# A change to a kernel

A Trainium2 kernel in raw Bass. Each change is traced through the code before it is run; then its result is given, and at the end why.

## The inputs

From the reference program:

~~~python
D_MODEL = 1024
BATCH = 1
SEQ = 128
DEPTH = 2
DEC_BATCH = 1
DEC_SEQ = 256
PAST_LEN = 128
GRID_W = 64
N_BRANCH = 4
BRANCH_W = D_MODEL // 4
POOL_GROUPS = 4
POOL_GC = BRANCH_W // POOL_GROUPS
POOL_WINDOWS = (2, 4, 8, 16)
DA_HEADS = 4
DA_HD = BRANCH_W // DA_HEADS
DA_D = DA_HD // 2
FT_GROUPS = 4
FT_GC = BRANCH_W // FT_GROUPS
MLA_HEADS = 4
MLA_NOPE = 64
MLA_ROPE = 32
MLA_V = 64
MLA_QK = MLA_NOPE + MLA_ROPE
Q_LORA = 192
KV_LORA = 128
FFN_HIDDEN = 2816
CONV_W = 3
ROPE_BASE = 10000.0
EPS = 1e-6
Q_BLOCK = 128
GATE_COLS = N_BRANCH * D_MODEL
POOL_COLS = BRANCH_W
DA_COLS = 3 * DA_HEADS * DA_HD
FT_COLS = BRANCH_W
MLA_COLS = Q_LORA + KV_LORA + MLA_ROPE
IN_COLS = GATE_COLS + POOL_COLS + DA_COLS + FT_COLS + MLA_COLS
IN_SPLITS = [GATE_COLS, GATE_COLS + POOL_COLS, GATE_COLS + POOL_COLS + DA_COLS,
             GATE_COLS + POOL_COLS + DA_COLS + FT_COLS]
kernel_name = 'hybrid_diffusion_prefix_trunk_step'
~~~

## The kernel

This version passes the check below. Parts that the changes do not touch are left out, as marked.

~~~python
# ... lines 1 to 3 stand in the diff
from concourse import mybir
F32 = mybir.dt.float32
F32R = mybir.dt.float32r
ACT = mybir.ActivationFunctionType
ALU = mybir.AluOpType
AX = mybir.AxisListType.X
P = 128
D = 1024
KD = D // P
DEPTH = 2
CTX, LAT, PAST = 128, 256, 128
L0 = CTX
TOK = CTX + LAT
GRID_W = 64
HEADS = 4
HD = 64
DAD = 32
QKW = 96
NOPE, ROPE, VW = 64, 32, 64
QL, KVL = 192, 128
FFN = 2816
FB = FFN // P
EPS = 1e-6
WINDOWS = (2, 4, 8, 16)
UNIT = KD * P
SLOTS = 4
U_MIX, U_GATE, U_BR, U_OUT, U_UP, U_DN = 13, 32, 8, 8, 2 * FB, 3 * KD
G0 = U_MIX
B0 = G0 + U_GATE
O0 = B0 + U_BR
P0 = O0 + U_OUT
D0 = P0 + U_UP
UNITS = D0 + U_DN
SKIP = 7
ADA = 48
HEAD = 16
# ... lines 40 to 62 stand in the diff
SINGLE = (16, 17)
UQ_BANK, UK_BANK = (3, 2, 6, 7), (2, 6, 7, 4)
FOURIER_BANK, POOL_BANK = (5, 2, 6), (3, 7)
STEPS = 24
MIX = ["xa0", "xa1", "q0", "q1", "k0", "k1", "xc0", "xc1", "v0", "v1", "cq", "ckv", "cqr"]
PJ = {n: i for i, n in enumerate(("xa0", "xa1", "xc0", "xc1", "q0", "q1", "k0", "k1", "cq", "ckv", "cqr"))}
SPLIT_ORDER = (0, 1, 4, 5, 2, 3, 6, 7)
SQUARES = 5
BRANCH = [(d, n) for d in range(2) for n in range(3)] + [(0, 3), (1, 3)] + [(d, n) for d in range(2, KD) for n in range(4)]
BRANCH_BANK = [(0, 1, 3, 6, 2, 4, 5)[use % 7] for use in range(len(BRANCH))]
OUT_BANK = (2, 5, 4, 0)
SUM_BANK = (4, 3)
GATED = 4
MERGED_AT = [BRANCH.index((d, 3)) + 1 for d in range(KD)]
HEAD_PARAMS = 8 + 8 + ADA
PCOL, _n = {}, 0
for _name, _w in (("g1", 8), ("g2", 8), ("b_ada", ADA), ("conv_w", 3 * 2 * FB), ("conv_b", 2 * FB),
                  ("pool_scale", 2), ("qn", 1), ("kn", 1), ("subln", 1), ("one_minus_init", 1),
                  ("lam_init", 1), ("lam", 4 * DAD), ("qa_a", 1), ("qa_b", 1), ("kvn", 1),
                  ("mqn", 1), ("mkn", 1), ("w_uq_a", HEADS * QKW), ("w_uq_b", HEADS * QKW),
                  ("w_ukv", HEADS * (NOPE + VW)), ("pool_w", 2 * P)):
    PCOL[_name] = (_n, _n + _w)
    _n += _w
PW = _n
SQUARED = ("q0", "q1", "k0", "k1", "cq", "ckv", "cqr")
CCOL = {n: (i * P, (i + 1) * P) for i, n in enumerate(("ones", "ident", "ones32", "ones64"))}
# ... lines 89 to 97 left out
HALF_C, HALF_L = CTX // 2 + 1, LAT // 2 + 1
# ... lines 99 to 116 left out
def program(nc, stream, start_w, ada_w, ada_rows, start_ada, params, caches, consts, time_consts, x_in, cond,
            y_out, k_out, v_out, ckv_out, krope_out):
    ctx = ExitStack()
    with ctx:
        def tile(name, width, offset, dt=F32, parts=P):
            offset = -(-offset // 32) * 32
            return nc.alloc_sbuf_tensor_at(name, [parts, width], dt, offset=offset), offset + 4 * width
# ... lines 124 to 128 left out
        x_t, o = tile("x", KD * TOK, o)
        ahi_t, o = tile("act_hi", KD * TOK, o, F32R)
        late_t, _ = tile("gated_late", KD * TOK, o)
        alo_at = -(-o // 32) * 32
        alo_t, o = tile("act_lo", KD * TOK, o, F32R)
        raw, whi, wlo = [], [], []
        for s in range(SLOTS):
            wlo.append(tile(f"w_lo{s}", UNIT, o, F32R)[0])
            t, o = tile(f"w_raw{s}", UNIT, o)
            raw.append(t)
            t, o = tile(f"w_hi{s}", UNIT, o, F32R)
            whi.append(t)
        ada, ada_at = [], o
        for s in range(2):
            t, o = tile(f"ada{s}", UNIT, o)
            ada.append(t)
        par, o = tile("params", PW, o)
        cn, o = tile("consts", CW, o)
        ca, o = tile("cached", HC, o)
        wide_t, o = tile("wide", KD * TOK, o)
        mod_t, o = tile("mod", ADA * 2, o)
        sc1_t, o = tile("scale1", 2 * KD, o)
        sc2_t, o = tile("scale2", 2 * KD, o)
        cond_t, o = tile("cond", 2 * KD, o)
# ... lines 153 to 159 stand in the diff
        tc, o = tile("time_consts", TW, tail)
        wa_t, o = tile("window_a", 2 * PADDED, o)
        wb_t, o = tile("window_b", 2 * PADDED, o)
        rs_at = -(-max(o, top + 7 * 4 * SKIP * P) // 32) * 32
        o = rs_at
        rs_t, o = tile("rstd", 4 * (TOK + PAST), o)
        z_t, o = tile("pool_z", 3 * 2 * P, o)
        fa_t, o = tile("fourier_a", 3 * 4 * P, o)
        prep_end = o
        gate_b, o = tile("gates_b", (U_GATE - PREP_GATES) * TOK, tail)
        o = max(o, prep_end)
        first_at = o
        br_t, o = tile("branch", 8 * TOK, o)
        val_at = o
        val_t, o = tile("val", 3 * HEADS * HD, o)
        vm_t, o = tile("mla_val", 4 * HEADS * VW, o)
        att = o
        pj_t, o = tile("proj", len(PJ) * TOK, att)
        qm_t, o = tile("mla_q", HEADS * TOK, o)
        km_t, o = tile("mla_k", HEADS * TOK, o)
        kmp_t, o = tile("mla_k_past", HEADS * PAST, o)
        lamp_t = tile("lam_prod", 2 * DAD, o)[0]
        pt_t, o = tile("probs_t", 384, o)
        rt_t, rt_end = tile("rope_tmp", 2 * LAT, nc.sbuf_usable_end - 4 * 2 * LAT - 32)
        assert o <= rt_end - 4 * 2 * LAT and rt_end <= nc.sbuf_usable_end, (o, nc.sbuf_usable_end)
        brh_t, o = tile("branch_hi", 6 * TOK, att, F32R)
        brl_t, _ = tile("branch_lo", 8 * TOK, first_at, F32R)
        mhi_t, o = tile("merged_hi", KD * TOK, o, F32R)
        mlo_t, o = tile("merged_lo", KD * TOK, o, F32R)
        ms_t, ms_end = tile("merge_sum", 4 * TOK, val_at)
        assert ms_end <= att
        assert o <= nc.sbuf_usable_end, (o, nc.sbuf_usable_end)
        ghi_t, o = tile("mlp_hi", FB * TOK, top, F32R)
        glo_t, o = tile("mlp_lo", FB * TOK, o, F32R)
        heada_t, heada_end = tile("ada_head_a", (KD - HOLE_LOW) * UNIT, o)
# ... lines 195 to 201 stand in the diff
        start_raw, start_hi, start_lo = [], [], []
        o, free = top, []
        for end in (rs_at, val_at):
            while o + 4 * SKIP * P <= end:
                free.append(o)
                o += 4 * SKIP * P
            o = rs_at + 4 * TOK
        for j in range(KD):
            start_raw.append(tile(f"start_raw{j}", SKIP * P, free[2 * j])[0])
            start_lo.append(tile(f"start_lo{j}", SKIP * P, free[2 * j], F32R)[0])
            start_hi.append(tile(f"start_hi{j}", SKIP * P, free[2 * j + 1], F32R)[0])
        start_ada_buf = [tile("start_ada0", 2 * UNIT, ada_at)[0]]
        o = rt_end - 4 * 2 * LAT - 4 * 2 * UNIT * (START_ADA - 1)
        assert o >= val_at
        for n in range(1, START_ADA):
            t, o = tile(f"start_ada{n}", 2 * UNIT, o)
            start_ada_buf.append(t)
        assert o <= rt_end - 4 * 2 * LAT
        late = blocks(late_t)
        x, ahi, alo, wide = blocks(x_t), blocks(ahi_t), blocks(alo_t), blocks(wide_t)
        mhi, mlo, br, pj = blocks(mhi_t), blocks(mlo_t), blocks(br_t), blocks(pj_t)
        brl, brh = blocks(brl_t), blocks(brh_t)
        ghi, glo = blocks(ghi_t), blocks(glo_t)
# ... lines 225 to 234 left out
        branch_hi = [brh[:, SPLIT_ORDER.index(b)] if b < 6 else ahi[:, b] for b in range(8)]
        branch_bank = [BRANCH_BANK[BRANCH.index((d, n))] for d in range(KD) for n in range(4)]
# ... lines 237 to 253 left out
        def pc(name, a=0, b=None, p0=0, p1=P):
            lo, hi = PCOL[name]
# ... lines 256 to 275 left out
        rows_read, spread_stored, spread_loaded = sem("rows_read"), sem("spread_stored"), sem("spread_loaded")
# ... lines 277 to 310 left out
        br_hi, br_lo = sem("branch_hi"), sem("branch_lo")
        br_done, gated_ready, merged_ready, mrg_hi, mrg_lo = (
            sem(n) for n in ("branch_done", "gated_ready", "merged_ready", "merged_hi", "merged_lo"))
        x1_ready, x2_ready = sem("x1_ready"), sem("x2_ready")
        tap1, conv_g, conv_v, mlp_tanh, mlp_full, mlp_hi, mlp_lo = (
            sem(n) for n in ("tap1", "conv_gate", "conv_val", "mlp_tanh", "mlp_full", "mlp_hi", "mlp_lo"))
        FROM = 1
        block = ctx.enter_context(nc.Block())
        @block.sync
        def _(sp):
            def load_ada(n):
                c = RING[n]
                sp.wait_ge(ada_done, max(RING[n - 2] + 1, HEAD) if n >= 2 else HEAD)
                sp.dma_start(ada[n % 2][:, :], ada_w[c - HEAD:c - HEAD + 1, :, :].rearrange("a p n -> (a p) n")).then_inc(ada_loaded[n % 2], 16)
            def load_norm_ada(l, n):
                c = NORM_ADA[l] + n
                sp.dma_start(norm_ada[n][:, :], ada_w[c - HEAD:c - HEAD + 1, :, :].rearrange("a p n -> (a p) n")
                             ).then_inc(norm_ada_loaded[n // 4], 16)
            def load_hole_ada(n):
                c = HOLE_ADA + n
                sp.dma_start(hole[n], ada_w[c - HEAD:c - HEAD + 1, :, :].rearrange("a p n -> (a p) n")
                             ).then_inc(hole_ada_loaded[n // 4], 16)
            def load_rows(b):
# ... lines 334 to 340 stand in the diff
                c0, c1 = h * KD // 2 * TOK, (h + 1) * KD // 2 * TOK
                sp.dma_start(x_t[:, c0:c1], x_in[:, c0:c1]).then_inc(x_loaded[h], 16)
            sp.dma_start(par[:, 0:HEAD_PARAMS], params[0:1, :, 0:HEAD_PARAMS].rearrange("a p n -> (a p) n")
                         ).then_inc(head_par_loaded, 16)
            for j in range(KD):
                if j >= START_ADA:
                    sp.wait_ge(ada_done, 2 * (j - START_ADA + 1))
                sp.dma_start(start_ada_buf[j % START_ADA][:, :], start_ada[j:j + 1, :, :].rearrange("a p n -> (a p) n")
                             ).then_inc(start_ada_loaded[j % START_ADA], 16)
                sp.dma_start(start_raw[j][:, :], start_w[j:j + 1, :, :].rearrange("a p n -> (a p) n")
                             ).then_inc(start_w_loaded[j], 16)
            for l in range(DEPTH):
                def load_unit(u, i=0):
                    n = l * UNITS + i * SLOTS + u - SKIP
                    if n >= SLOTS:
                        sp.wait_ge(unit_done, FROM + SKIP + n - SLOTS + 1)
                    sp.dma_start(raw[n % SLOTS][:, :],
                                 stream[n:n + 1, :, :].rearrange("a p n -> (a p) n")
                                 ).then_inc(raw_loaded[n % SLOTS], 16)
                def load_params(c0, c1, done):
                    sp.dma_start(par[:, c0:c1], params[l:l + 1, :, c0:c1].rearrange("a p n -> (a p) n")).then_inc(done, 16)
                if l == 0:
                    for u in range(SKIP, SKIP + SLOTS):
                        load_unit(u)
                load_params(HEAD_PARAMS, PW, par_loaded)
                sp.dma_start(ca[:, :], caches[l:l + 1, :, :].rearrange("a p n -> (a p) n")).then_inc(par_loaded, 16)
# ... lines 367 to 377 stand in the diff
                        for t in range(2):
                            sp.dma_start(cond_rows[t, :, :].rearrange("k p -> p k"), conds[:, :, t]).then_inc(spread_stored, 16)
                sp.dma_start(tc[:, :], time_consts).then_inc(tc_loaded, 16)
                first_step = G0 + PREP_GATES
                for u in range(SLOTS if l else SKIP + SLOTS, first_step + SLOTS):
                    load_unit(u)
                    if l == 0 and u - SLOTS in MIX_ADA:
# ... lines 385 to 391 stand in the diff
                            load_ada(ring)
                            ring += 1
                    load_unit(first_step + SLOTS + i)
                for u in range(first_step + SLOTS + STEPS, O0 + SLOTS):
                    load_unit(u)
                sp.wait_ge(gated_ready, FROM + (l + 1) * KD * 4)
                for n in range(4):
                    load_norm_ada(l, n)
                for u in range(O0 + SLOTS, P0 + SLOTS):
                    load_unit(u)
                    if u - O0 - SLOTS in (1, 2, 3, 4):
# ... lines 403 to 419 stand in the diff
                                     ).then_inc(head_par_loaded, 16)
                if l < DEPTH - 1:
                    for n, u in enumerate(range(D0 + SLOTS, UNITS + SLOTS)):
                        load_unit(u)
                        if n == 1:
# ... lines 425 to 432 stand in the diff
            for k0, k1 in ((0, 6), (6, 7), (7, 8)):
                sp.wait_ge(x2_ready, FROM + (DEPTH - 1) * KD + k1)
                sp.dma_start(y_out[:, k0 * TOK:k1 * TOK], x_t[:, k0 * TOK:k1 * TOK]).then_inc(y_stored, 16)
            sp.wait_ge(y_stored, 48)
            sp.wait_ge(stored, 16 * 4 * DEPTH)
        @block.gpsimd
        def _(pool):
            nc.gpsimd.memset(small[:, 0:1], EPS).then_inc(eps_ready, 1)
            own = Links(pool, pool_own)
            for l in range(DEPTH):
                def sum_squares(n):
                    at = (l * 2 + n - 1) * SQUARES
                    pool.wait_ge(sq_ready, at + 2)
                    own(nc.gpsimd.tensor_tensor(wide[:, 0:2, :], wide[:, 0:2, :], wide[:, 2:4, :], ALU.add))
                    pool.wait_ge(sq_ready, at + 3)
                    own(nc.gpsimd.tensor_tensor(wide[:, 4, :], wide[:, 4, :], wide[:, 5, :], ALU.add))
                    own.wait(1)
                    own(nc.gpsimd.tensor_tensor(wide[:, 0, :], wide[:, 0, :], wide[:, 1, :], ALU.add))
                    own.wait()
                    nc.gpsimd.tensor_tensor(wide[:, 0, :], wide[:, 0, :], wide[:, 4, :], ALU.add).then_inc(sq_summed, 1)
                if l > 0:
                    sum_squares(0)
                G, pieces = nc.gpsimd, ((PAD, 0, CTX), (2 * PAD + CTX, L0, LAT))
# ... lines 456 to 476 left out
                for rows, w in ((dn, win_b), (up, win_a)):
                    for c, t, n in pieces:
                        own(G.tensor_tensor(w[rows, :, c:c + n], w[rows, :, c:c + n], counts[rows, :, t:t + n], ALU.mult))
# ... lines 480 to 490 left out
                for i, (rows, w) in enumerate(((dn, win_b), (up, win_a))):
                    for c, t, n in pieces:
                        G.tensor_tensor(zz[rows, 0:2, t:t + n], w[rows, :, c:c + n], src[rows, :, t:t + n], ALU.subtract
# ... lines 494 to 496 left out
                for b in range(2):
                    pool.wait_ge(fourier_read, l * 2 + b + 1)
                    even, odd, out = waves[b][:, 0, :], waves[b][:, 1, :], br[:, 4 + b, :]
                    for c, t, n in ((0, 0, CTX), (HALF_C, L0, LAT)):
# ... lines 501 to 515 left out
        def _(act):
# ... lines 517 to 532 left out
            for l in range(DEPTH):
# ... lines 534 to 575 left out
                for u in range(U_MIX):
# ... lines 577 to 585 left out
                    if name in PJ:
                        rows = QKW if name == "cqr" else P
                        b = u if u < (3 if l else SKIP) else u % 2
                        A(pj[0:rows, PJ[name], :], bank[b][0:rows, 0:TOK], ACT.Copy).then_inc(mix_out, 1)
# ... lines 590 to 593 left out
                    if name in SQUARED:
                        i, rows = SQUARED.index(name), NOPE if name == "cqr" else P
                        act.wait_ge(mix_out, l * U_MIX + u + 1)
                        A(wide[0:rows, i, :], pj[0:rows, PJ[name], :], ACT.Square).then_inc(psq, 1)
# ... lines 598 to 720 left out
                for i in range(FB // 2):
                    for j in range(2):
                        u = P0 + 2 * j
                        p = l * FB + i * 2 + j
# ... lines 725 to 727 left out
                        act.wait_ge(mlp_lo, FROM + l * FB + i * 2 + j)
                        for m in range(2):
                            col = i * 4 + 2 * j + m
                            A(f[:, m, :], bank[2 * j + m][:, 0:TOK], ACT.Identity,
                              scale=pc("conv_w", 2 * FB + col, 2 * FB + col + 1),
# ... lines 733 to 754 left out
        def _(dve):
# ... lines 756 to 779 left out
            for l in range(DEPTH):
# ... lines 781 to 787 left out
                def modulation(at, q):
                    b, c0 = mod_bank(at, q)
                    k0, t0 = 8 * CHUNK[q], LAT if q == 4 else 0
                    dve.wait_ge(ada_done, ADA_AT[at, q, KD - 1] + 1)
                    own.wait()
                    V.transpose(rt_t[:, t0:t0 + KD * STRIP], bank[b][:, c0:c0 + KD * STRIP]).then_inc(mod_read, 1)
                    dve.wait_ge(mod_read, FROM + READ_AT[at, q] + 1)
                    ins = V.tensor_tensor(mod[:, k0:k0 + KD, :], turned_mod[:, t0 // STRIP:t0 // STRIP + KD, 0:2],
                                          pc("b_ada", k0, k0 + KD).unsqueeze(2).to_broadcast([P, KD, 2]), ALU.add)
                    if q == 5:
                        ins.then_inc(gate2_ready, 1)
                    else:
                        own(ins)
                def row_products(o0, o1):
                    for o in range(o0, o1):
                        b, t = o // 2, o % 2
                        q, e = ROWS[b]
                        if o == 0:
                            dve.wait_ge(spread_loaded, 32)
                        if t == 0:
                            dve.wait_ge(rows_loaded[b % 2], 16 * (b // 2 + 1))
                        at = 8 * CHUNK[q] + e
                        if o > 0:
                            dve.wait_ge(rows_read, o)
                        V.scalar_tensor_tensor(prod_t[:, :], ada[b % 2][:, :], 1.0, spread[:, t, :], ALU.mult, ALU.mult,
# ... lines 813 to 819 stand in the diff
                        ins.then_inc(shift_ready, 1)
                    else:
                        own(ins)
                def scales(out, k0, gain):
                    own.wait()
                    own(V.scalar_tensor_tensor(out, mod[:, k0:k0 + KD, :], 1.0,
                                               pc(gain).unsqueeze(2).to_broadcast([P, KD, 2]), ALU.add, ALU.mult))
                def norm(n):
                    scale, shift = (sc1, mod[:, 0:8, :]) if n == 0 else (sc2, mod[:, 24:32, :])
                    own.wait()
                    dve.wait_ge(rstd_ready, l * 2 + n + 1)
                    for k in range(KD + 1):
                        if k < KD:
                            for a, b, c in RANGES:
                                ins = V.scalar_tensor_tensor(wide[:, k, a:b], x[:, k, a:b], scale[:, k, c:c + 1],
                                                             rsn[:, a:b], ALU.mult, ALU.mult)
                            ins.then_inc(norm_full, 1)
                        if k == 1 and n == 0 and l > 0:
                            dve.wait_ge(ada_done, HOLE_ADA + HOLE_LOW)
                        if k >= 1:
                            dve.wait_ge(norm_hi, (l * 2 + n) * KD + k)
                            for a, b, c in RANGES:
                                ins = V.scalar_tensor_tensor(alo[:, k - 1, a:b], wide[:, k - 1, a:b], shift[:, k - 1, c:c + 1],
# ... lines 843 to 848 left out
                def start_norm(j):
# ... lines 850 to 859 left out
                    V.tensor_tensor(mod[:, j:2 * KD:KD, :], turned_block[:, :, 0:2],
                                    pc("b_ada", 0, 2 * KD)[:, j:2 * KD:KD].unsqueeze(2).to_broadcast([P, 2, 2]), ALU.add
# ... lines 862 to 883 left out
                else:
                    dve.wait_ge(shift_ready, l)
                    norm(0)
                    modulation(l, 3)
# ... lines 888 to 899 left out
                for u in range(1 if l else SKIP + 1, U_MIX):
# ... lines 901 to 903 left out
                    if u == U_MIX - 2:
                        for i, (name, gain) in enumerate((("q0", "qn"), ("q1", "qn"), ("k0", "kn"), ("k1", "kn"))):
# ... lines 906 to 908 left out
                    if u == U_MIX - 1:
                        for i, (n0, n1) in enumerate((("q0", "q1"), ("k0", "k1"))):
# ... lines 911 to 916 left out
                            own(V.tensor_tensor(tmp, tmp, cc("sin").unsqueeze(1).to_broadcast([P, 2, LAT]), ALU.mult))
                            own(V.tensor_tensor(xs, xs, cc("cos").unsqueeze(1).to_broadcast([P, 2, LAT]), ALU.mult))
                            own.wait()
                            V.tensor_tensor(xs, xs, tmp, ALU.add).then_inc(da_roped, 1)
                if l == 0:
                    dve.wait_ge(da_roped, FROM + 2)
                    modulation(0, 2)
# ... lines 924 to 955 left out
                def rope(i):
# ... lines 957 to 966 left out
                    own(V.tensor_tensor(tmp, tmp, cc("sin", NOPE, QKW).unsqueeze(1).to_broadcast([ROPE, 2, LAT]), ALU.mult))
                    own(V.tensor_tensor(xs, xs, cc("cos", NOPE, QKW).unsqueeze(1).to_broadcast([ROPE, 2, LAT]), ALU.mult))
# ... lines 969 to 1001 left out
                for i in range(STEPS):
# ... lines 1003 to 1036 left out
                    if i in MOD_STEP[l]:
                        dve.wait_ge(mla_roped, FROM + (l + 1) * 4)
                        modulation(l, MOD_STEP[l][i])
# ... lines 1040 to 1052 left out
                    else:
                        dve.wait_ge(unit_done, FROM + l * UNITS + B0 + d + 1)
                    if d >= GATED:
                        dve.wait_ge(merged_ready, l * KD + d - GATED + 1)
                    V.scalar_tensor_tensor(gated[d % GATED][:, n, :], gates[n * KD + d], 1.0,
                                           bank[branch_bank[4 * d + n]][:, 0:TOK],
                                           ALU.add, ALU.mult).then_inc(gated_ready, 1)
                    if n == 3 and 1 <= d < KD - 1:
                        split(B0 + d + 2)
                        if d == KD - 2:
                            split(O0 + 1)
                        if 2 <= d < KD - 2:
                            merged_low(d - 2)
                split(O0 + 2)
                for d in range(KD - 4, KD):
                    merged_low(d)
                def residual(d, b, gate0, done):
                    for a, e, c in RANGES:
                        ins = V.scalar_tensor_tensor(x[:, d, a:e], bank[b][:, a:e], mod[:, gate0 + d, c:c + 1], x[:, d, a:e],
                                                     ALU.mult, ALU.add)
                    ins.then_inc(done, 1)
                for d in range(KD):
                    dve.wait_ge(unit_done, FROM + l * UNITS + O0 + d + 1)
                    residual(d, OUT_BANK[d % 4], 16, x1_ready)
# ... lines 1077 to 1083 stand in the diff
                modulation(l, 5)
                for i in range(FB // 2):
                    for j in range(2):
                        u = P0 + 2 * j
                        p = l * FB + i * 2 + j
                        f = ftmp[:, j]
                        split(u + 3, i)
                        for m in range(2):
                            dve.wait_ge(tap1, 2 * p + m + 1)
                            b = bank[2 * j + m]
                            col = i * 4 + 2 * j + m
                            before, behind = pc("conv_w", col, col + 1), pc("conv_w", 4 * FB + col, 4 * FB + col + 1)
                            for a, e, _ in RANGES:
                                own(V.scalar_tensor_tensor(f[:, m, a + 1:e], b[:, a:e - 1], before, f[:, m, a + 1:e],
                                                           ALU.mult, ALU.add))
                            own.wait()
                            for a, e, _ in RANGES:
                                ins = V.scalar_tensor_tensor(f[:, m, a:e - 1], b[:, a + 1:e], behind, f[:, m, a:e - 1],
                                                             ALU.mult, ALU.add)
                            ins.then_inc((conv_g, conv_v)[m], 1)
                        dve.wait_ge(mlp_tanh, p + 1)
                        own(V.scalar_tensor_tensor(f[:, 2, :], f[:, 2, :], 1.0, f[:, 0, :], ALU.add, ALU.mult))
                        own.wait()
                        dve.wait_ge(conv_v, FROM + p + 2)
                        V.scalar_tensor_tensor(f[:, 3, :], f[:, 2, :], 0.5, f[:, 1, :], ALU.mult, ALU.mult).then_inc(mlp_full, 1)
                        split(u + 4, i)
                        dve.wait_ge(mlp_hi, p + 1)
# ... lines 1111 to 1131 stand in the diff
                    dve.wait_ge(unit_done, FROM + l * UNITS + D0 + 3 * d + 3)
                    residual(d, d % 4, 40, x2_ready)
# ... lines 1134 to 1139 stand in the diff
            T = nc.tensor
            def modulate(w, c):
                at, q, k = ADA_ORDER[c]
                b, c0 = mod_bank(at, q)
                n = 2 * P
                for strip in range(4):
                    p0 = STRIP * strip
                    ins = T.matmul(bank[b][p0:p0 + STRIP, c0:c0 + n], conds[:, k, :], w[:, strip * n:(strip + 1) * n],
                                   start=k == 0, stop=k == KD - 1)
                ins.then_inc(ada_done, 1)
            def ring_ada(c0, c1):
                for c in range(c0, c1):
                    at, q, k = ADA_ORDER[c]
                    n = RING.index(c)
                    if k == 0:
                        pe.wait_ge(mod_read, FROM + READ_AT[at, q])
                    pe.wait_ge(ada_loaded[n % 2], 16 * (n // 2 + 1))
                    modulate(ada[n % 2], c)
            def norm_units(l):
                pe.wait_ge(mod_read, FROM + READ_AT[l, 5])
                for n in range(KD):
                    if n % 4 == 0:
                        pe.wait_ge(norm_ada_loaded[n // 4], 64 * (l + 1))
                    modulate(norm_ada[n], NORM_ADA[l] + n)
            def hole_units():
                pe.wait_ge(mod_read, FROM + READ_AT[1, 3])
# ... lines 1166 to 1170 left out
            for l in range(DEPTH):
# ... lines 1172 to 1175 left out
                def dense(out, u, ws, hi, lo, first=True, last=True):
                    s = (l * UNITS + u - SKIP) % SLOTS
                    n = len(ws)
                    for k, w in enumerate(ws):
                        T.matmul(out, wb[s][0][:, w, :], hi[k], start=first and k == 0, stop=False)
                        T.matmul(out, wb[s][0][:, w, :], lo[k], start=False, stop=False)
                        ins = T.matmul(out, wb[s][1][:, w, :], hi[k], start=False, stop=last and k == n - 1)
# ... lines 1183 to 1257 left out
                def values(u):
# ... lines 1259 to 1261 left out
                    for t, c0 in enumerate(TILES):
# ... lines 1263 to 1273 left out
                for u in range(3 if l else SKIP, U_MIX):
# ... lines 1275 to 1291 left out
                    if l == 0 and MIX[u] != "v1" and u + (MIX[u] == "v0") in MIX_ADA:
                        c = HEAD + 2 * MIX_ADA.index(u + (MIX[u] == "v0"))
                        ring_ada(c, c + 2)
# ... lines 1295 to 1303 left out
                pe.wait_ge(mod_read, FROM + READ_AT[l, 3] + l)
# ... lines 1305 to 1362 left out
                for t, c0 in enumerate(TILES):
# ... lines 1364 to 1394 left out
                def pair_scores(i):
# ... lines 1396 to 1399 left out
                    rows = [slice(r * DAD, (r + 1) * DAD) for r in range(4)]
                    qs = [pj[r, PJ["q0"] + b, q0:q0 + P] for r in rows]
                    for r in range(4):
                        keys = pj[rows[r], PJ["k0"] + b, 0:CTX] if qt == 0 else pj[rows[r], PJ["k0"] + b, L0:TOK]
                        ins = T.matmul(bank[SCORE_BANK[r]][:, 0:CTX if qt == 0 else LAT], qs[r], keys, start=True, stop=True)
                    if qt:
                        for r in range(4):
                            ins = T.matmul(bank[SCORE_BANK[r]][:, LAT:LAT + PAST], qs[r], ca[rows[r], b * PAST:(b + 1) * PAST],
                                           start=True, stop=True)
                    ins.then_inc(scores_done, 2)
                def scores(i):
# ... lines 1411 to 1415 left out
                    else:
                        T.matmul(out[:, 0:LAT], q, km[0:QKW, h, L0:TOK], start=True, stop=True)
                        ins = T.matmul(out[:, LAT:LAT + PAST], q, kmp[0:QKW, h, :], start=True, stop=True)
# ... lines 1419 to 1426 left out
                def weigh(i):
# ... lines 1428 to 1432 left out
                    for k, t in enumerate(blocks_of):
# ... lines 1434 to 1444 left out
                for i in range(STEPS):
                    if i == 12:
                        pe.wait_ge(uk_normed, (l + 1) * 5)
                    if i == 16:
                        pe.wait_ge(mla_roped, FROM + (l + 1) * 4)
                    if i in SINGLE:
                        pe.wait_ge(exp_done, l * STEPS + i)
                        scores(i)
                    elif i >= 12 and i % 2 == 0:
                        pe.wait_ge(exp_done, l * STEPS + i)
                        if i == 18:
                            pe.wait_ge(subrs, (l + 1) * 2)
                        scores(i)
                        scores(i + 1)
                    elif i % 2 == 0:
                        pair_scores(i)
                    if i == 2:
                        pe.wait_ge(fourier_read, (l + 1) * 2)
                    if i >= 2:
                        turn(i - 2)
                    if i == 16:
                        pe.wait_ge(subsq, l + 1)
                        for b in range(2):
                            T.matmul(bank[(6, 3)[b]][:, 0:TOK], cc("ones64"), wide[:, b, :], start=True, stop=True).then_inc(subss, 1)
# ... lines 1469 to 1478 stand in the diff
                    if use >= 7:
                        pe.wait_ge(gated_ready, FROM + l * KD * 4 + use - 6)
                    else:
                        semaphore, count = ((gate_ready, (l + 1) * U_GATE), (gate_ready, (l + 1) * U_GATE),
                                            (exp_done, (l + 1) * STEPS), (subrs, (l + 1) * 2),
                                            (exp_done, (l + 1) * STEPS), (turned_out, FROM + (l + 1) * STEPS),
                                            (av_out, FROM + (l + 1) * 6))[use]
                        pe.wait_ge(semaphore, count)
                    pe.wait_ge(br_lo, l * 8 + (2, 6, 4, 8)[n])
                    ins = dense(bank[branch_bank[4 * d + n]][:, 0:TOK], B0 + d, (2 * n, 2 * n + 1),
                                branch_hi[2 * n:2 * n + 2], [brl[:, 2 * n, :], brl[:, 2 * n + 1, :]])
                    ins.then_inc(br_done if n < 3 else unit_done, 1)
                for d, n in BRANCH:
                    if n == 0:
                        unit_ready(B0 + d)
                    branch(d, n)
                    if (d, n) == (0, 0):
                        turn(STEPS - 1)
                    if (d, n) == (0, 2):
                        weigh(STEPS - 1)
                MH = [mhi[:, k, :] for k in range(KD)]
                ML = [mlo[:, k, :] for k in range(KD)]
                pe.wait_ge(gated_ready, FROM + (l + 1) * KD * 4 - 4)
# ... lines 1502 to 1514 left out
                for i in range(U_UP // SLOTS - 1):
                    for j in range(SLOTS):
                        unit_ready(P0 + SLOTS + j, i)
                        pe.wait_ge((conv_g, conv_v)[j % 2], FROM + l * FB + i * 2 + 2 + j // 2)
                        dense(bank[j][:, 0:TOK], P0 + j, range(KD), HI, LO).then_inc(unit_done, 1)
                for i in range(2):
                    for d in range(4):
                        pe.wait_ge(x2_ready, FROM + l * KD + i * (d + 1))
                        for q in range(3):
# ... lines 1524 to 1526 left out
                            n = min(KD, FB - k0)
                            pe.wait_ge(mlp_lo, FROM + 1 + l * FB + k0 + n)
                            dense(bank[d][:, 0:TOK], u, range(n), [ghi[:, k0 + k, :] for k in range(n)],
                                  [glo[:, k0 + k, :] for k in range(n)], first=q == 0, last=q == 2).then_inc(unit_done, 1)
def _constants():
    import numpy as np
# ... lines 1533 to 1546 left out
    t = np.arange(LAT)
    for name, fn in (("cos", np.cos), ("sin", np.sin)):
        rows = fn((t // GRID_W).astype(f)[None, :] * inv[:, None])
        cols = fn((t % GRID_W).astype(f)[None, :] * inv[:, None])
        s = -1 if name == "sin" else 1
        put(name, np.tile(np.concatenate([s * rows, rows, s * cols, cols]), (4, 1)))
    tc = np.zeros((P, TW), f)
    for n_tok, t0, f0 in ((CTX, 0, TF_C), (LAT, L0, TF_L)):
        tt = np.arange(n_tok)
        tiles = n_tok // P
        for g, w in enumerate(WINDOWS):
# ... lines 1558 to 1561 left out
        for q, m in enumerate((np.cos(ang) * s, -np.sin(ang) * s)):
# ... lines 1563 to 1567 left out
def kernel(**inputs):
    import numpy as np
    import concourse.bacc as bacc
    from concourse.bass_utils import run_bass_kernel_spmd
# ... lines 1572 to 1577 left out
    ada = np.zeros((len(ADA_ORDER), P, UNIT), f)
    par = np.zeros((DEPTH, P, PW), f)
    cache = np.zeros((DEPTH, P, HC), f)
    for l in range(DEPTH):
# ... lines 1582 to 1584 left out
        last = np.zeros((D, P), f)
        last[:, 0:NOPE] = ml[:, P:QL]
        last[:, NOPE:QKW] = ml[:, QL + KVL:]
        mix = np.concatenate([xa, qkv[:, 0:4 * P], xc, qkv[:, 4 * P:], ml[:, 0:P], ml[:, QL:QL + KVL], last], axis=1)
        s = stream[l * UNITS:(l + 1) * UNITS]
        s[0:G0] = units(mix, U_MIX)
        v = MIX.index("v0")
# ... lines 1592 to 1595 left out
        up = units(w["w_up"][l], 2 * FB)
        s[P0:D0:2], s[P0 + 1:D0:2] = up[:FB], up[FB:]
        dn = w["w_down"][l].reshape(FB, P, KD, P).transpose(2, 1, 0, 3)
# ... lines 1599 to 1602 left out
        for c, (at, q, k) in enumerate(ADA_ORDER):
            if at == l:
                ada[c] = m[CHUNK[q], k]
        def put(name, a):
            a = np.asarray(a)
            par[l, :a.shape[0], PCOL[name][0]:PCOL[name][0] + a.shape[1]] = a
        put("g1", w["g_norm1"][l].reshape(KD, P).T)
        put("g2", w["g_norm2"][l].reshape(KD, P).T)
        put("b_ada", w["b_ada"][l].reshape(ADA, P).T)
        put("conv_w", w["conv_w"][l].reshape(3, 2, FB, P).transpose(3, 0, 2, 1).reshape(P, -1))
        put("conv_b", w["conv_b"][l].reshape(2, FB, P).transpose(2, 1, 0).reshape(P, -1))
# ... lines 1614 to 1629 left out
        for b in range(2):
            for q in range(2):
                c = PCOL["pool_w"][0] + b * P + q * HD
# ... lines 1633 to 1638 left out
    ada_rows = np.stack([m[CHUNK[q], e] for q, e in ROWS])
# ... lines 1640 to 1644 left out
    x_in[:, :, L0:] = w["x_sample"][0].reshape(LAT, KD, P).transpose(2, 1, 0)
    cond = np.stack([w["c_ctx"].reshape(KD, P).T, w["c"][0].reshape(KD, P).T], axis=2).reshape(P, 2 * KD)
    cn, tc = _constants()
    arrays = {"stream": np.ascontiguousarray(stream[SKIP:]), "start_w": np.ascontiguousarray(start_w),
              "ada_w": np.ascontiguousarray(ada[HEAD:]), "ada_rows": np.ascontiguousarray(ada_rows), "start_ada": np.ascontiguousarray(start_ada), "params": par, "caches": cache, "consts": cn, "time_consts": tc,
# ... lines 1650 to 1659 left out
    y_sample = y[:, :, L0:].transpose(2, 1, 0).reshape(1, LAT, D)
# ... lines 1661 to 1665 left out
~~~

## The check

Each version is built for the chip and then run in the instruction-level simulator with its race detector on. The run must end, and the outputs must be finite and agree with the reference within bounds. A version can fail by a data race, a semaphore race, a deadlock, NaN or inf, wrong values, a read of memory that it has not written, or a refusal by the build. The simulator fills memory that was never written with NaN and refuses most reads of bytes that still belong to an earlier tile. The race detector takes semaphore waits and drains, with what follows from them, as order. Queue order serves between TensorE's matmuls and transposes, except in the row-tile case below; on another engine it does not order a compute instruction's write after an earlier compute instruction's read, whatever the distance. It also counts as data races, when nothing orders them, two engines on one PSUM bank and 32-partition quadrant, reads included; two matmuls from different row tiles of one tiling mode into one bank and quadrant; and two Pool instructions in which different Q7 cores both read or both write the same 16 partitions, the cores being counted from each operand's start partition. A wait on an engine's compute instruction covers its earlier compute instructions. Most reads of SBUF or PSUM bytes last written under another tensor's name are refused, padding included.

## Change 1, to the kernel above

~~~diff
--- before.py
+++ after.py
@@ -1,3 +1,4 @@
+import itertools
 import math
 from contextlib import ExitStack
 import concourse.bass as bass
@@ -40,23 +41,24 @@
 START_ADA = 6
 WARM = 11
 CHUNK = (1, 0, 2, 3, 4, 5)
-ADA_ORDER = [(0, q, k) for q in range(6) for k in range(KD)] + [(1, q, k) for q in range(3, 6) for k in range(KD)]
+ADA_ORDER = [(0, q, k) for q in range(6) for k in range(KD)] + [(1, q, k) for q in (3, 5) for k in range(KD)]
 ADA_AT = {unit: c for c, unit in enumerate(ADA_ORDER)}
-READ_AT = {pair: n for n, pair in enumerate([(0, q) for q in range(6)] + [(1, q) for q in range(3, 6)])}
-ATTN_ADA = (HEAD + KD, 56)
+READ_AT = {pair: n for n, pair in enumerate([(0, q) for q in range(6)] + [(1, q) for q in (3, 5)])}
+ATTN_ADA = HEAD + KD
 MIX_ADA = (7, 9, 10, 12)
-NORM_ADA = (40, 64)
+NORM_ADA = (40, 56)
 HOLE_ADA = 48
-RING = [*range(16, 40), *range(56, 64)]
-ADA_STEP = ([0] * 12 + [2, 0, 2, 2, 0, 2, 0, 2, 0, 2, 2, 2], [0] * 12 + [2, 0, 2, 0, 2, 0, 2, 0, 0, 0, 0, 0])
-ADA_TAIL = (0, 0)
+RING = range(16, 40)
+STEPS_ALL = 24
+ADA_STEP = ([0] * 12 + [2, 0, 2, 2, 0, 2, 0, 2, 0, 2, 2, 2], [0] * STEPS_ALL)
 MOD_STEP = ({18: 3}, {})
-ROWS = [(q, e) for q in range(3) for e in range(KD)]
+ROW_CHUNKS = (0, 1, 2, 4)
+ROWS = [(q, e) for q in ROW_CHUNKS for e in range(KD)]
 ROW_OPS = 2 * len(ROWS)
-UP_ROWS = 2 * (FB // 2)
-DOWN_ROWS = [UP_ROWS + n for n in (4, 8, 11, 14, 17, 20, 23, 26)]
+UP_ROWS = [1 + (p % 3 == 2) for p in range(FB)]
+DOWN_ROWS = [1, 1, 2, 1, 2, 2] + [1, 1, 2] * 5 + [1, 2, 2]
+ROWS_AFTER = list(itertools.accumulate(UP_ROWS + DOWN_ROWS))
 HOLE_LOW = 3
-ROW_LOADS = (0, 1, 3, 5, 7, 9, 11, 13, 14, 16, 18, 20)
 STRIP = 32
 PREP_GATES = 8
 SCORE_BANK = (2, 3, 6, 7)
@@ -153,7 +155,6 @@
         conds_t, o = tile("cond_silu", STRIP * KD, o)
         condx_t, o = tile("cond_raw", 2 * KD, o)
         sm, o = tile("small", 24, o)
-        bias_t, o = tile("bias_next", KD * 3, o)
         top = o
         gate_a, o = tile("gates_a", PREP_GATES * TOK, top)
         tail = o
@@ -195,7 +196,8 @@
         headb_t, _ = tile("ada_head_b", HOLE_LOW * UNIT, alo_at)
         spread_t, spread_end = tile("cond_spread", 2 * D, heada_end)
         prod_t, prod_end = tile("row_products", D, spread_end)
-        assert prod_end <= rt_end - 4 * 2 * LAT
+        bias_t, bias_end = tile("bias_next", ADA, prod_end)
+        assert bias_end <= rt_end - 4 * 2 * LAT
         norm_ada = [tile(f"ada_norm{n}", UNIT, top + 4 * UNIT * a)[0] for n, a in enumerate((0, 1, 2, 3, 4, 5, 8, 9))]
         ft_t, o = tile("mlp_tmp", 2 * 4 * TOK, o)
         assert o <= nc.sbuf_usable_end, (o, nc.sbuf_usable_end)
@@ -334,7 +336,12 @@
                 if b >= 2:
                     sp.wait_ge(rows_read, 2 * (b - 1))
                 sp.dma_start(ada[b % 2][:, :], ada_rows[b:b + 1, :, :].rearrange("a p n -> (a p) n")).then_inc(rows_loaded[b % 2], 16)
-            ring = 0
+            def load_rows_behind(o):
+                nonlocal row
+                while row < len(ROWS) and 2 * (row - 1) <= o:
+                    load_rows(row)
+                    row += 1
+            ring, row = 0, 0
             sp.dma_start(cond_t[:, :], cond).then_inc(cond_loaded, 16)
             sp.dma_start(cn[:, 0:P], consts[:, 0:P]).then_inc(ones_loaded, 16)
             for h in range(2):
@@ -367,11 +374,10 @@
                 if l == 0:
                     sp.dma_start(cn[:, P:CW], consts[:, P:CW]).then_inc(consts_loaded, 16)
                 sp.wait_ge(x2_ready, FROM + l * KD)
-                if l > 0:
-                    sp.wait_ge(rows_read, ROW_OPS)
-                load_ada(ring)
-                load_ada(ring + 1)
-                ring += 2
+                if l == 0:
+                    load_ada(ring)
+                    load_ada(ring + 1)
+                    ring += 2
                 if l == 0:
                     sp.wait_ge(unit_done, FROM + SKIP)
                     with nc.allow_non_contiguous_dma(reason="2048 numbers, once"):
@@ -385,7 +391,7 @@
                         load_ada(ring)
                         load_ada(ring + 1)
                         ring += 2
-                last = RING.index(ATTN_ADA[l]) + sum(ADA_STEP[l]) + ADA_TAIL[l]
+                last = len(RING)
                 for i in range(STEPS):
                     for _ in range(ADA_STEP[l][i]):
                         if ring < last:
@@ -403,17 +409,16 @@
                         load_norm_ada(l, u - O0 - 1)
                 if l < DEPTH - 1:
                     sp.wait_ge(ada_done, RING[ring - 1] + 1)
-                    load_rows(0)
-                    load_rows(1)
+                    load_rows_behind(0)
                     sp.wait_ge(spread_stored, 32)
                     sp.dma_start(spread_t[:, :], cond_rows.rearrange("t k p -> (t k p)").unsqueeze(0).to_broadcast([P, 2 * D])
                                  ).then_inc(spread_loaded, 16)
-                    sp.dma_start(bias_t[:, :], params[l + 1, :, PCOL["b_ada"][0]:PCOL["b_ada"][0] + 3 * KD]).then_inc(spread_loaded, 16)
+                    sp.dma_start(bias_t[:, :], params[l + 1, :, PCOL["b_ada"][0]:PCOL["b_ada"][1]]).then_inc(spread_loaded, 16)
                 for i in range(U_UP // SLOTS):
                     for j in range(SLOTS):
                         load_unit(P0 + SLOTS + j, i)
                     if l < DEPTH - 1 and i >= 1:
-                        load_rows(i + 1)
+                        load_rows_behind(ROWS_AFTER[2 * i - 1])
                     if l < DEPTH - 1 and i == 1:
                         sp.wait_ge(gate2_ready, l + 1)
                         sp.dma_start(par[:, 0:HEAD_PARAMS], params[l + 1:l + 2, :, 0:HEAD_PARAMS].rearrange("a p n -> (a p) n")
@@ -425,8 +430,7 @@
                             sp.wait_ge(mlp_lo, FROM + 1 + (l + 1) * FB)
                         if 2 <= n < 2 + KD:
                             load_hole_ada(n - 2)
-                        if n in ROW_LOADS:
-                            load_rows(UP_ROWS // 2 + 1 + ROW_LOADS.index(n))
+                        load_rows_behind(ROWS_AFTER[FB - 1 + n])
                 else:
                     for u in range(D0 + SLOTS, UNITS):
                         load_unit(u)
@@ -813,7 +817,7 @@
                                                accum_out=mod[:, at, t:t + 1]).then_inc(rows_read, 1)
                 def row_bias(q):
                     k0 = 8 * CHUNK[q]
-                    dve.wait_ge(rows_read, 2 * KD * (q + 1))
+                    dve.wait_ge(rows_read, 2 * KD * (ROW_CHUNKS.index(q) + 1))
                     ins = V.tensor_tensor(mod[:, k0:k0 + KD, :], mod[:, k0:k0 + KD, :],
                                           bias_t[:, k0:k0 + KD].unsqueeze(2).to_broadcast([P, KD, 2]), ALU.add)
                     if q == 1:
@@ -1077,7 +1081,8 @@
                     if d < KD - 1:
                         split(O0 + d + 3)
                     if d == 0:
-                        modulation(l, 4)
+                        if l == 0:
+                            modulation(l, 4)
                         scales(sc2, 32, "g2")
                 split(P0 + 2)
                 norm(1)
@@ -1111,21 +1116,18 @@
                         low(glo[:, i * 2 + j, :], f[:, 3, :],
                             ghi[:, i * 2 + j, :]).then_inc(mlp_lo, 1)
                         if l < DEPTH - 1:
-                            row_products(i * 2 + j, i * 2 + j + 1)
+                            row_products(ROWS_AFTER[i * 2 + j] - UP_ROWS[i * 2 + j], ROWS_AFTER[i * 2 + j])
                 if l < DEPTH - 1:
                     dve.wait_ge(head_par_loaded, 16 * l + 32)
                     row_bias(0)
                     scales(sc1, 8, "g1")
                 dve.wait_ge(gate2_ready, l + 1)
-                rows = UP_ROWS
                 for d in range(KD):
                     for u in range(3 * d, 3 * d + 3):
                         if u + 3 < U_DN:
                             split(D0 + u + 3)
                         if l < DEPTH - 1:
-                            more = DOWN_ROWS[d] if u == 3 * d + 2 else rows + 1
-                            row_products(rows, more)
-                            rows = more
+                            row_products(ROWS_AFTER[FB + u] - DOWN_ROWS[u], ROWS_AFTER[FB + u])
                     if d == KD - 1 and l < DEPTH - 1:
                         split(UNITS)
                         split(UNITS + 1)
@@ -1134,6 +1136,7 @@
                 if l < DEPTH - 1:
                     row_bias(1)
                     row_bias(2)
+                    row_bias(4)
                     split(UNITS + 2)
         @block.tensor
         def _(pe):
@@ -1469,10 +1472,9 @@
                     gate(PREP_GATES + i)
                     if i >= 3 and i % 2 == 1:
                         weigh(i - 2)
-                    c = ATTN_ADA[l] + sum(ADA_STEP[l][:i])
-                    ring_ada(c, c + ADA_STEP[l][i])
-                c = ATTN_ADA[l] + sum(ADA_STEP[l])
-                ring_ada(c, c + ADA_TAIL[l])
+                    if l == 0:
+                        c = ATTN_ADA + sum(ADA_STEP[l][:i])
+                        ring_ada(c, c + ADA_STEP[l][i])
                 turn(STEPS - 2)
                 def branch(d, n):
                     use = BRANCH.index((d, n))
~~~

### Trace

1. Hunks in order.
- Import: `itertools`.
- Constants: `ADA_ORDER`, `READ_AT`, `NORM_ADA`, `RING` lose the (1, 4) chunk. `ROW_CHUNKS = (0, 1, 2, 4)` makes 32 rows. `UP_ROWS`, `DOWN_ROWS` become per-unit counts and `ROWS_AFTER` their running sum. `ROW_LOADS`, `ADA_TAIL` go.
- Tiles: `bias_t` leaves its place before `top`, grows to `ADA` columns and follows `prod_t`.
- SP: `load_rows_behind(o)` replaces fixed row loads (`ada[b % 2]`, `rows_loaded`, `rows_read`).
- SP: the two `load_ada` at the layer start run for l == 0 only, and the `rows_read >= ROW_OPS` wait goes. `last = len(RING)`.
- SP: `bias_t` is loaded with all 48 columns.
- DVE: the `row_bias` wait uses the chunk's place in `ROW_CHUNKS`. `modulation(l, 4)` runs for l == 0 only.
- DVE: `row_products` takes ranges from `ROWS_AFTER`. `row_bias(4)` is new.
- PE: `ring_ada` in the attention steps runs for l == 0 only, and the tail goes.

2. Ada order. Chunks (0, 0..5) take 0..47, (1, 3) takes 48..55, (1, 5) takes 56..63. `HOLE_ADA = 48` and `NORM_ADA = (40, 56)` match. `NORM_ADA[1] + n` minus `HEAD` gives DRAM rows 40..47, and `ada[HEAD:]` has 48 rows. In bounds.

3. Does the ring still balance in layer 0? The loader issues 2 at the layer start and the `MIX_ADA` pairs. On PE, `c = HEAD + 2 * MIX_ADA.index(...)` covers 16..23 and `ATTN_ADA` is 24. `ADA_STEP[0]` has eight entries of 2, so 16 units: 24..39. `RING` is range(16, 40), 24 entries. With `last = 24`, `ring < last` stops the loader at 24. Then `ada_done >= RING[23] + 1 = 40` is met by PE. In layer 1 no `load_ada` is called at the start, the steps are all 0, and PE skips `ring_ada`. Balanced.

4. `mod_read`. `READ_AT` gives 0..5 for layer 0, (1, 3) = 6, (1, 5) = 7. In layer 1 DVE transposes for q = 3 and then 5, with no (1, 4) between. `norm_units(1)` waits for FROM + 7, which is reached once (1, 3) is read. Another PE wait, `READ_AT[l, 3] + l`, is also FROM + 7. Both are reachable.

5. Is mod[:, 32:40] still in use in layer 0 when row products for q = 4 write it? Its reader is `scales(sc2, 32, "g2")` at d == 0 of the output projection, before `norm(1)` on DVE. `norm(1)` opens with `own.wait()`, and `scales` is recorded with `own(...)`. The first q = 4 product is op 48, far into the down projection. The read is complete. In layer 1, chunk 3 fills mod[:, 24:32] and leaves 32..39 alone. This suspicion closes.

6. `bias_t` at its new place. Its load follows the `load_unit` calls up to P0 + SLOTS - 1, the last of which waits on `unit_done` for unit P0 - 1, and stands right behind the `spread_t` load under the same waits. `row_products` at o == 0 waits `spread_loaded >= 32`, both DMAs at their full 16, before `row_bias` reads. Size grows from 24 to 48 columns, 192 bytes per partition. `bias_end`, to be held against the limit `rt_end - 4 * 2 * LAT`, depends on widths in left-out lines, so the total cannot be formed.

7. Row loader. `load_rows_behind(0)`: 2 * (row - 1) <= 0 admits rows 0 and 1. At i = 1, `ROWS_AFTER[1] = 2` admits row 2, which waits `rows_read >= 2`, reached after p = 1. At i = 2, `ROWS_AFTER[3] = 5` admits row 3 (4 <= 5), waiting for 4. At i = 10, `ROWS_AFTER[19] = 20 + 6 = 26` admits row 14.
Do DVE's needs outrun this? In pass i it reaches at most three ops beyond A = `ROWS_AFTER[2i-1]`, so its last op is A + 2, in row A // 2 + 1, which 2 * (row - 1) <= A admits. The SP wait in pass i asks only for products of pass i - 1. At down step n the loader uses `ROWS_AFTER[21+n]` and DVE runs at most two ops beyond it, last op R + 1, whose row is also admitted. No cycle between SP and DVE here.

8. Do the per-unit counts add up to the number of row operations? `ROW_OPS = 2 * 32 = 64`, that is, ops 0..63.
- `UP_ROWS`: FB = 2816 / 128 = 22, so p = 0..21. p % 3 == 2 holds at 2, 5, 8, 11, 14, 17, 20: seven. Sum 22 + 7 = 29.
- `DOWN_ROWS`: [1, 1, 2, 1, 2, 2] sums to 9 over 6 entries. [1, 1, 2] * 5 sums to 20 over 15. [1, 2, 2] sums to 5 over 3. That is 24 entries, matching `U_DN = 24`, and the sum is 34.
- Total 29 + 34 = 63, not 64. `ROWS_AFTER` has 46 entries and `ROWS_AFTER[45] = 63`.
For comparison, the earlier constants gave 22 + 26 = 48 = 2 * 24, exact.

9. What DVE issues. First trips: p = 0 gives `row_products(0, 1)`, p = 1 gives (1, 2), p = 2 gives (2, 4). At p = 21 it is (28, 29). Down: u = 0 gives (29, 30), u = 5 ends at 38, u = 20 ends at 58, u = 21 gives (58, 59), u = 22 gives (59, 61), u = 23 gives (61, 63). The range is half open, so the last op is 62: row b = 31, t = 0. Op 63 (q = 4, e = 7, t = 1) is never issued.

10. Is anything waiting for it? `V.scalar_tensor_tensor(...).then_inc(rows_read, 1)` increments once per op, so 63 in all. `row_bias(1)` waits 2 * 8 * 2 = 32 and `row_bias(2)` waits 48, both met. The new `row_bias(4)` runs `dve.wait_ge(rows_read, 2 * KD * (ROW_CHUNKS.index(q) + 1))` with index 3: 2 * 8 * 4 = 64. Could `rows_read` start at 1, as the FROM semaphores suggest? Its users add no FROM. `dve.wait_ge(rows_read, o)` before op o means all o earlier ops are finished, and a start of 1 would make that one short. Nor do printed lines show any other increment. The count stops at 63.

11. Consequence. DVE stops at `row_bias(4)` at the end of layer 0, before `split(UNITS + 2)` and everything in layer 1. No later DVE product can help, being behind the wait on the same queue. PE and ACT in layer 1 then lack DVE's normalization. SP's last row load (row 31) waits for only 60 and passes, so it hides nothing.

12. Ranking. Nothing traced before this point fails. The missing op would also leave one column of `mod` stale, but the wait of 64 comes first and holds on every schedule. The finding is a wait for 64 on a semaphore that reaches 63: a hang is forecast.

Verdict before the run: it deadlocks (chance of passing: 3 in 100).

### Result

The version deadlocked.

~~~text
DeadlockException: Deadlock detected!
simulate(): machine quiescent with 29 timeline(s) still parked — deadlock:
  core 0 I-10283: parked on SemWait { wait: SyncWait { sync_type: semaphore, id: 164, ant_name: Some("norm_lo"), wait_mode: sem_ge_imm, wait_value: Some(17), wait_reg: None }, receive_overhead_ns: 12 }
  core 0 I-2050: parked on SemWait { wait: SyncWait { sync_type: semaphore, id: 162, ant_name: Some("norm_full"), wait_mode: sem_ge_imm, wait_value: Some(17), wait_reg: None }, receive_overhead_ns: 8 }
  core 0 I-4596: parked on SemWait { wait: SyncWait { sync_type: semaphore, id: 112, ant_name: Some("rows_read"), wait_mode: sem_ge_imm, wait_value: Some(64), wait_reg: None }, receive_overhead_ns: 7 }
[cut]
~~~

## Trying a fix

Steps 8 to 10 found this fault: `row_bias(4)` waits for 64, the `rows_read` value in the I-10283-following list's third line, while `ROWS_AFTER[45]` is 63. The `norm_full` and `norm_lo` waits for 17 are layer 1's first norm, behind DVE. `DOWN_ROWS` must sum to 35.

~~~diff
--- before.py
+++ after.py
@@ -57,5 +57,5 @@
 ROW_OPS = 2 * len(ROWS)
 UP_ROWS = [1 + (p % 3 == 2) for p in range(FB)]
-DOWN_ROWS = [1, 1, 2, 1, 2, 2] + [1, 1, 2] * 5 + [1, 2, 2]
+DOWN_ROWS = [1, 1, 2, 1, 2, 2] + [1, 1, 2] * 5 + [2, 2, 2]
 ROWS_AFTER = list(itertools.accumulate(UP_ROWS + DOWN_ROWS))
 HOLE_LOW = 3
~~~

The sum becomes 29 + 35 = 64, so u = 21, 22 and 23 issue ops 58 to 63 and the wait is met. No unit takes more than two ops. The loader admits row 31 at n = 22, where `ROWS_AFTER[43]` is 60, before DVE needs it at u = 23. The remaining risk is a fault hidden behind the hang, such as a reuse of the bytes of `bias_t` or a bank choice in the left-out `mod_bank`. Chance of passing: 86 in 100.

The patched version passed the check.

The run confirms the count: every `rows_read` wait is met, and no second fault showed. The patched version was not run on a chip. The patch cures the fault, because op 63 is now issued; it adds no wait and gives up no part of the change. By the count, another 1 in `DOWN_ROWS` could have been raised instead; that was not run. The bytes of `bias_t` and `mod_bank`, named as risks, caused no failure in the simulator.

## Why change 1 failed

The rule comes from the code: a greater-or-equal wait passes only if the semaphore's start value and its increments together reach the value that the wait names; `rows_read` gets one increment for each product. The earlier kernel was protected by exact counts, 22 + 26 = 48 products for 24 rows, and its largest wait was 48. A chip would be harmed too, since in the printed code nothing else raises the semaphore; not run there.

The trace in hindsight. The forecast was right, and by the real cause. Steps 8, 9 and 10 decided it, and they hold on a recount, as do the row loader's bounds in step 7. Step 6 left the space total open because widths are not printed; the build of this version, and the pass of the patched version, settle it for the builder. The patched version's pass also supports steps 3 to 5 and 7, the balance of the ring, the `mod_read` waits, the reuse of `mod` and the loader's order, under the simulator only.

To carry over. When a schedule of work counts is rewritten by hand and a wait expects the full total, add up the list and compare it with the largest wait value, including the waits that the change adds.
